# Transformer layer: gated linear attention, mLSTM, squared-ReLU feed-forward, adaptive modulation

A Trainium2 kernel in Tile, and a series of changes to it. Each change is traced through the code, then its result is given.

The kernel runs one layer over 512 tokens: modulation, input projections, four gated-linear-attention heads, four mLSTM heads, the output projection, a normalisation, a squared-ReLU feed-forward and a final normalisation. Each large matmul splits its operands into `hi` and `lo` tiles and sums three products in a PSUM bank, while weights stream through the `strm` pool in units of two K tiles. The Python generator `background` traces the bias matvecs and those of the `G1`, `SC2`, `SH2` and `G2` modulations piece by piece between the steps of the projection groups, so the place of its writes depends on how many steps have been taken. The pools `mix` and `ypool` hold the mixer's tiles and are released before `ff` opens. Tracked tile dependencies supply all semaphores, and slots are shared by tag.

## The inputs

The reference program's inputs, by name, type and shape:

~~~text
x: float32 [1, 512, 2048]
c: float32 [1, 2048]
w_ada: float32 [1, 2048, 12288]
b_ada: float32 [1, 12288]
w_in: float32 [1, 2048, 6168]
gla_w_alpha_up: float32 [1, 16, 512]
gla_b_alpha: float32 [1, 512]
gla_norm_g: float32 [1, 1024]
mlstm_conv_w: float32 [1, 4, 1024]
mlstm_conv_b: float32 [1, 1024]
mlstm_b_i: float32 [1, 4]
mlstm_b_f: float32 [1, 4]
mlstm_norm_g: float32 [1, 1024]
w_out: float32 [1, 2048, 2048]
ln1_g: float32 [1, 2048]
ln1_b: float32 [1, 2048]
w_ff1: float32 [1, 2048, 8192]
w_ff2: float32 [1, 8192, 2048]
ln2_g: float32 [1, 2048]
ln2_b: float32 [1, 2048]
~~~

## The kernel

This version passes the check below.

~~~python
import numpy as np
from contextlib import ExitStack
import concourse.bass as bass
import concourse.tile as tile
from concourse import mybir
from concourse.masks import make_identity
from concourse._compat import with_exitstack
F32 = mybir.dt.float32
F32R = mybir.dt.float32r
I32 = mybir.dt.int32
AF = mybir.ActivationFunctionType
ALU = mybir.AluOpType
PSUM = bass.MemoryType.PSUM
P = 128
S = 512
NT = S // P
D = 2048
KT = D // P
DFF = 4 * D
NH = 4
DV = 256
CB = 512
NCB = D // CB
ALPHA = 2.0 ** 0.25
EPS = 1e-5
HC = 8
RATE = 1.6
TB = 7
TAU = 16.0
QSCALE = 128.0 ** -0.5
GQ, GK, GV, GR, GA = 0, 512, 1024, 2048, 3072
MQ, MK, MV, MO, MI = 3088, 3600, 4112, 5136, 6160
SH1, SC1, G1, SH2, SC2, G2 = range(6)
@with_exitstack
def trunk_layer_kernel(
    ctx: ExitStack, tc: tile.TileContext,
    x, c, w_ada, b_ada, w_in, w_alpha, b_alpha, gla_g, conv_w, conv_b,
    b_i, b_f, ml_g, w_out, ln1_g, ln1_b, w_ff1, w_ff2, ln2_g, ln2_b, out,
):
    nc = tc.nc
    V, A, T, G = nc.vector, nc.scalar, nc.tensor, nc.gpsimd
    const = ctx.enter_context(tc.tile_pool(name="const", bufs=1))
    uy = ctx.enter_context(tc.tile_pool(name="uy", bufs=KT))
    strm = ctx.enter_context(tc.tile_pool(name="strm", bufs=3))
    ps = ctx.enter_context(tc.tile_pool(name="ps", bufs=6, space=PSUM))
    pa = ctx.enter_context(tc.tile_pool(name="pa", bufs=2, space=PSUM))
    def mm_bank(name):
        return ps.tile([P, CB], F32, tag="mm", name=name)
    def aux_bank(name):
        return pa.tile([P, CB], F32, tag="aux", name=name)
    ident = const.tile([P, P], F32, name="ident")
    make_identity(nc, ident)
    ones = const.tile([P, P], F32, name="ones")
    G.memset(ones, 1.0)
    neghalf = const.tile([P, 16], F32, name="neghalf")
    G.memset(neghalf, -0.5)
    rows_c = const.tile([KT, P], F32, name="rows_c")
    nc.sync.dma_start(rows_c, c.rearrange("o (j p) -> (o j) p", p=P))
    ctp = aux_bank("ctp")
    T.transpose(ctp[:, :KT], rows_c, ident[:KT, :KT])
    cs = const.tile([P, KT], F32, name="cs")
    A.activation(cs, ctp[:, :KT], AF.Silu)
    def load_cols(name, parts):
        n = sum(r for _, r in parts)
        rt = strm.tile([n, P], F32, tag="raw", bufs=4, name=name + "_r")
        at = 0
        for ap, r in parts:
            nc.scalar.dma_start(rt[at:at + r, :], ap)
            at += r
        tp = aux_bank(name + "_p")
        T.transpose(tp[:, :n], rt, ident[:n, :n])
        ct = const.tile([P, n], F32, name=name + "_c")
        V.tensor_copy(ct, tp[:, :n])
        return ct
    def rows(ap):
        return ap.rearrange("o (j p) -> (o j) p", p=P)
    cA = load_cols("cA", [(rows(b_ada), 96), (rows(b_alpha), 4), (rows(gla_g), 8)])
    cB = load_cols("cB", [(rows(conv_w[0:1]), 8), (rows(conv_w[1:2]), 8),
                          (rows(conv_w[2:3]), 8), (rows(conv_w[3:4]), 8),
                          (rows(conv_b), 8), (rows(ml_g), 8),
                          (rows(ln1_g), KT), (rows(ln1_b), KT)])
    bal_c, glg_c = cA[:, 96:100], cA[:, 100:108]
    cvw_c, cvb_c, mlg_c = cB[:, 0:32], cB[:, 32:40], cB[:, 40:48]
    l1g_c, l1b_c = cB[:, 48:64], cB[:, 64:80]
    mod = const.tile([P, 96], F32, name="mod")
    def split(hi, lo, src, eng=None):
        A.copy(hi, src)
        (eng or V).tensor_tensor(lo, src, hi, ALU.subtract)
    def raw_unit(src, r0, c0, n, name):
        raw = strm.tile([P, 2, CB], F32, tag="raw", bufs=4, name=name)
        nc.sync.dma_start(raw[:, :, :n],
                          src[r0:r0 + 2 * P, c0:c0 + n].rearrange("(t p) c -> p t c", p=P))
        return raw
    def w_unit(src, r0, c0, n, name, eng=None):
        raw = raw_unit(src, r0, c0, n, name + "r")
        hi = strm.tile([P, 2, CB], F32R, tag="hi", name=name + "h")
        lo = strm.tile([P, 2, CB], F32R, tag="lo", name=name + "l")
        split(hi[:, :, :n], lo[:, :, :n], raw[:, :, :n], eng)
        return hi, lo
    def matvec(src, c0, scal, name):
        acc = strm.tile([P, CB], F32, tag="aacc", bufs=2, name=name)
        for kp in range(KT // 2):
            raw = raw_unit(src, kp * 2 * P, c0, CB, f"{name}_{kp}")
            for t in range(2):
                k = 2 * kp + t
                if k == 0:
                    V.tensor_scalar(acc, raw[:, t, :], scal(0), None, ALU.mult)
                else:
                    V.scalar_tensor_tensor(acc, raw[:, t, :], scal(k), acc, ALU.mult, ALU.add)
            yield
        return acc
    def to_cols(acc, name):
        mp = aux_bank(name)
        for i in range(4):
            T.matmul(mp[:, i:i + 1], lhsT=acc[:, i * P:(i + 1) * P], rhs=ones[:, 0:1],
                     start=True, stop=True)
        return mp[:, :4]
    def ada_block(v, b):
        acc = yield from matvec(w_ada, v * D + b * CB, lambda k: cs[:, k:k + 1], f"wa{v}_{b}")
        o = v * KT + b * 4
        V.tensor_tensor(mod[:, o:o + 4], to_cols(acc, f"mp{v}_{b}"), cA[:, o:o + 4], ALU.add)
        if v in (SC1, SC2):
            V.tensor_scalar(mod[:, o:o + 4], mod[:, o:o + 4], 1.0, None, ALU.add)
        yield
    def modc(v, k):
        return mod[:, v * KT + k:v * KT + k + 1]
    bqk = const.tile([P, 8], F32, name="bqk")
    gv_bias, mods_done = [], []
    def background():
        for i, c0 in enumerate((GQ, GK)):
            acc = yield from matvec(w_in, c0, lambda k: modc(SH1, k), f"bqk{i}")
            V.tensor_copy(bqk[:, 4 * i:4 * i + 4], to_cols(acc, f"bqkp{i}"))
        acc = yield from matvec(w_in, GV, lambda k: modc(SH1, k), "bgv")
        bb = aux_bank("bgvp")
        T.matmul(bb, lhsT=ones, rhs=acc, start=True, stop=True)
        for tt in range(NT):
            o = gv[tt][:, 0:2, 0:DV]
            V.tensor_tensor(o, o, bb.rearrange("p (h d) -> p h d", d=DV), ALU.add)
        gv_bias.append(True)
        yield
        for v in (G1, SC2, SH2, G2):
            for b in range(NCB):
                yield from ada_block(v, b)
            if v == SH2:
                mods_done.append(True)
    bg = background()
    def bg_step(n=1):
        for _ in range(n):
            next(bg, None)
    credit = [0.0]
    def bg1(kp):
        credit[0] += RATE
        n = int(credit[0])
        credit[0] -= n
        bg_step(n)
    def bg2(kp):
        bg_step(3)
    u_hi, u_lo = [None] * KT, [None] * KT
    def uy_tiles(k, name):
        h = uy.tile([P, S], F32R, tag="h", name=f"{name}h{k}")
        l = uy.tile([P, S], F32R, tag="l", name=f"{name}l{k}")
        return h, l
    def mm_T(bank, whi, wlo, t, j, k, act, last, tk=slice(0, S)):
        uh, ul = act[0][k][:, tk], act[1][k][:, tk]
        sl = slice(j * P, (j + 1) * P)
        T.matmul(bank, lhsT=whi[:, t, sl], rhs=uh, start=k == 0, stop=False)
        T.matmul(bank, lhsT=whi[:, t, sl], rhs=ul, start=False, stop=False)
        T.matmul(bank, lhsT=wlo[:, t, sl], rhs=uh, start=False, stop=k == last)
    def mm_N(bank, whi, wlo, t, tt, k, act, last):
        uh, ul = act[0][k], act[1][k]
        sl = slice(tt * P, (tt + 1) * P)
        T.matmul(bank, lhsT=uh[:, sl], rhs=whi[:, t, :], start=k == 0, stop=False)
        T.matmul(bank, lhsT=uh[:, sl], rhs=wlo[:, t, :], start=False, stop=False)
        T.matmul(bank, lhsT=ul[:, sl], rhs=whi[:, t, :], start=False, stop=k == last)
    def group_T(src, c0, name, act, step=None, n=CB, banks=None, tk=slice(0, S)):
        banks = banks or [mm_bank(f"{name}b{j}") for j in range(n // P)]
        for kp in range(KT // 2):
            hi, lo = w_unit(src, kp * 2 * P, c0, n, f"{name}w{kp}")
            for j in range(n // P):
                for t in range(2):
                    mm_T(banks[j][:, tk], hi, lo, t, j, 2 * kp + t, act, KT - 1, tk)
            if step:
                step(kp)
        return banks
    def group_N(src, r0, c0, nk, name, act, step=None, tts=range(NT)):
        banks = {tt: mm_bank(f"{name}b{tt}") for tt in tts}
        for kp in range(nk // 2):
            hi, lo = w_unit(src, r0 + kp * 2 * P, c0, CB, f"{name}w{kp}")
            for tt in tts:
                for t in range(2):
                    mm_N(banks[tt], hi, lo, t, tt, 2 * kp + t, act, nk - 1)
            if step:
                step(kp)
        return banks
    ypool = tc.alloc_tile_pool(name="ypool", bufs=NT)
    mix = tc.alloc_tile_pool(name="mix", bufs=1)
    def tt2k(name, shape=(P, S)):
        return mix.tile(list(shape), F32, tag="t", bufs=TB, name=name)
    gq, gk = [], []
    first = [(GQ, 512), (GK, 256)]
    fbanks = [mm_bank(f"f{j}") for j in range(6)]
    act_u = (u_hi, u_lo)
    xr = x.rearrange("(t p) d -> p t d", p=P)
    xbs = []
    def u_tile(k, name, shift):
        xb = xbs[k // 4]
        i = k % 4
        tp = aux_bank(f"{name}p{k}")
        for t in range(NT):
            T.transpose(tp[:, t * P:(t + 1) * P], xb[:, t, i * P:(i + 1) * P], ident)
        uf = tt2k(f"{name}f{k}")
        if shift:
            A.activation(uf, tp, AF.Identity, bias=modc(SH1, k), scale=modc(SC1, k))
        else:
            A.activation(uf, tp, AF.Copy, scale=modc(SC1, k))
        u_hi[k], u_lo[k] = uy_tiles(k, name)
        split(u_hi[k], u_lo[k], uf)
    for b in range(NCB):
        xb = ypool.tile([P, NT, CB], F32, tag="y", name=f"xb{b}")
        nc.sync.dma_start(xb, xr[:, :, b * CB:(b + 1) * CB])
        xbs.append(xb)
        for _ in ada_block(SC1, b):
            pass
        for i in range(4):
            u_tile(4 * b + i, "xs", False)
        for kp in (2 * b, 2 * b + 1):
            jb = 0
            for c0, n in first:
                hi, lo = w_unit(w_in, kp * 2 * P, c0, n, f"f{c0}_{kp}", G)
                for j in range(n // P):
                    for t in range(2):
                        mm_T(fbanks[jb + j], hi, lo, t, j, 2 * kp + t, act_u, KT - 1)
                jb += n // P
    def shifts():
        for b in range(NCB):
            yield from ada_block(SH1, b)
    sh = shifts()
    def sh_step(kp):
        for _ in range(3):
            next(sh, None)
    def evac_qk(bank, name, scale=None, pad=0):
        o = mix.tile([P, 516], F32, tag="qk", bufs=8, name=name)
        if pad:
            G.memset(o[:, 0:pad], 0.0)
        if scale is None:
            A.copy(o[:, pad:pad + S], bank)
        else:
            A.activation(o[:, pad:pad + S], bank, AF.Copy, scale=scale)
        return o
    for h in range(NH):
        gq.append(evac_qk(fbanks[h], f"gq{h}"))
    for h in range(2):
        gk.append(evac_qk(fbanks[4 + h], f"gk{h}"))
    for j, bk in enumerate(group_T(w_in, GK + 256, "gk", act_u, sh_step, 256)):
        gk.append(evac_qk(bk, f"gk{2 + j}"))
    def v_tiles(name):
        vt = [mix.tile([P, NH, 258], F32, tag="v", bufs=NT, name=f"{name}{t}") for t in range(NT)]
        for t in vt:
            G.memset(t[:, :, 256:258], 1.0)
        return vt
    def proj_v(c0, name, vt, gs, step):
        for g in gs:
            banks = group_N(w_in, 0, c0 + g * CB, KT, f"{name}{g}", act_u, step)
            for tt in range(NT):
                A.copy(vt[tt][:, 2 * g:2 * g + 2, 0:DV],
                       banks[tt].rearrange("p (h d) -> p h d", d=DV))
    gv = v_tiles("gv")
    proj_v(GV, "gv", gv, (0,), sh_step)
    for _ in sh:
        pass
    for k in range(KT):
        u_tile(k, "u", True)
    wg = strm.tile([P, 2, CB], F32, tag="raw", bufs=4, name="wg")
    wgr = wg.rearrange("p a b -> p (a b)")[:, :KT * 24].rearrange("p (k c) -> p k c", c=24)
    with nc.allow_non_contiguous_dma(reason="narrow gate columns"):
        nc.scalar.dma_start(wgr[:, :, 0:16], w_in[:, GA:GA + 16].rearrange("(k p) c -> p k c", p=P))
        nc.scalar.dma_start(wgr[:, :, 16:24], w_in[:, MI:MI + 8].rearrange("(k p) c -> p k c", p=P))
    gbank = mm_bank("gates")
    for half in range(2):
        ghi = strm.tile([P, 8, P], F32R, tag="hi", name=f"ghi{half}")
        glo = strm.tile([P, 8, P], F32R, tag="lo", name=f"glo{half}")
        G.memset(ghi.bitcast(F32), 0.0)
        G.memset(glo.bitcast(F32), 0.0)
        ks = slice(half * 8, half * 8 + 8)
        for a, b_, o in ((0, 16, 0), (16, 20, 32), (20, 24, 64)):
            split(ghi[:, :, o:o + b_ - a], glo[:, :, o:o + b_ - a], wgr[:, ks, a:b_])
        for k in range(8):
            mm_T(gbank, ghi, glo, k, 0, half * 8 + k, act_u, KT - 1)
    gall = mix.tile([P, S], F32, tag="row", bufs=3, name="gall")
    A.copy(gall, gbank)
    gaT = gall[:16]
    wal = mix.tile([16, S], F32, tag="row", bufs=3, name="wal")
    nc.scalar.dma_start(wal, w_alpha)
    bif = mix.tile([NH, 2], F32, name="bif")
    with nc.allow_non_contiguous_dma(reason="eight values"):
        nc.scalar.dma_start(bif[:, 0:1], b_i.rearrange("o h -> h o"))
        nc.scalar.dma_start(bif[:, 1:2], b_f.rearrange("o h -> h o"))
    proj_v(GV, "gv", gv, (1,), bg2)
    while not gv_bias:
        bg_step()
    y = [ypool.tile([P, D], F32, tag="y", name=f"y{t}") for t in range(NT)]
    maskbig = const.tile([P, P], F32, name="maskbig")
    G.memset(maskbig, 0.0)
    G.affine_select(out=maskbig, in_=maskbig, pattern=[[1, P]], compare_op=ALU.is_ge,
                    fill=1e30, base=0, channel_multiplier=-1)
    keep = const.tile([P, P], I32, name="keep")
    keepf = tt2k("keepf", (P, P))
    G.affine_select(out=keepf, in_=ones, pattern=[[1, P]], compare_op=ALU.is_ge,
                    fill=0.0, base=0, channel_multiplier=-1)
    V.tensor_copy(keep, keepf)
    sTb = []
    for i in range(2):
        z = const.tile([P, P], F32, name=f"sT{i}")
        G.memset(z, 0.0)
        sTb.append(z)
    def log_sigmoid(z, name, shape=(P, S)):
        e = tt2k(name + "e", shape)
        A.activation(e, z, AF.Abs)
        A.activation(e, e, AF.Exp, scale=-1.0)
        A.activation(e, e, AF.Ln, bias=1.0)
        o = tt2k(name + "o", shape)
        V.scalar_tensor_tensor(o, z, 0.0, e, ALU.min, ALU.subtract)
        return o
    gss = mix.tile([P, NH, NT], F32, name="gss")
    grs = mix.tile([P, NH, NT], F32, name="grs")
    def gla_head(h):
        zb = aux_bank(f"z{h}")
        T.matmul(zb, lhsT=wal[:, h * P:(h + 1) * P], rhs=gaT, start=True, stop=True)
        z = tt2k(f"gz{h}")
        V.tensor_scalar(z, zb, bal_c[:, h:h + 1], None, ALU.add)
        la = log_sigmoid(z, f"gl{h}")
        V.tensor_scalar(la, la, 1.0 / TAU, None, ALU.mult)
        c64, c128 = tt2k(f"c64_{h}"), tt2k(f"c128_{h}")
        for n in range(8):
            sl = slice(n * 64, n * 64 + 64)
            V.tensor_tensor_scan(c64[:, sl], ones[:, :64], la[:, sl], 0.0, ALU.mult, ALU.add)
        for n in range(NT):
            sl = slice(n * P, n * P + P)
            V.tensor_tensor_scan(c128[:, sl], ones, la[:, sl], 0.0, ALU.mult, ALU.add)
        q, k = gq[h][:, :S], gk[h][:, :S]
        V.tensor_scalar(q, q, bqk[:, h:h + 1], QSCALE, ALU.add, ALU.mult)
        V.tensor_scalar(k, k, bqk[:, 4 + h:5 + h], None, ALU.add)
        q1, k2 = tt2k(f"q1_{h}"), tt2k(f"k2_{h}")
        k3 = mix.tile([P, NT, 64], F32, tag="k3", bufs=2, name=f"k3_{h}")
        A.activation(q1, c64, AF.Exp)
        A.activation(k2, c64, AF.Exp, scale=-1.0)
        dec = mix.tile([P, NT], F32, tag="dec", bufs=2, name=f"dec{h}")
        A.activation(dec, c128[:, P - 1::P], AF.Exp)
        for n in range(NT):
            A.activation(k3[:, n, :], c64[:, n * P:n * P + 64], AF.Exp, scale=-1.0,
                         bias=c64[:, n * P + 63:n * P + 64])
        V.tensor_tensor(q1, q1, q, ALU.mult)
        V.tensor_tensor(k2, k2, k, ALU.mult)
        V.tensor_tensor(k3, k3, k.rearrange("p (n c) -> p n c", c=P)[:, :, 0:64], ALU.mult)
        e5 = tt2k(f"e5_{h}")
        for n in range(NT):
            sl = slice(n * P, n * P + P)
            A.activation(e5[:, sl], c128[:, sl], AF.Exp, scale=-1.0,
                         bias=c128[:, n * P + P - 1:n * P + P])
        A.activation(c128, c128, AF.Exp)
        q4, k5 = c128, e5
        V.tensor_tensor(k5, e5, k, ALU.mult)
        V.tensor_tensor(q4, c128, q, ALU.mult)
        st = mix.tile([P, 258], F32, tag="st", bufs=4, name=f"gS{h}")
        for n in range(NT):
            sl = slice(n * P, n * P + P)
            sp = aux_bank(f"gs{h}_{n}")
            T.matmul(sp[:, :P], lhsT=k2[:, sl], rhs=q1[:, sl], start=True, stop=True)
            T.matmul(sp[:64, 64:P], lhsT=k3[:, n, :], rhs=q1[:, n * P + 64:n * P + P],
                     start=True, stop=True)
            sT = sTb[(h * NT + n) % 2]
            V.copy_predicated(sT, keep, sp[:, :P])
            v = gv[n][:, h, :DV]
            ob = aux_bank(f"go{h}_{n}")
            T.matmul(ob[:, :DV], lhsT=sT, rhs=v, start=True, stop=n == 0)
            if n:
                T.matmul(ob[:, :DV], lhsT=q4[:, sl], rhs=st[:, :DV], start=False, stop=True)
            yo = y[n][:, h * DV:(h + 1) * DV]
            A.copy(yo, ob[:, :DV])
            A.activation(ob[:, :DV], yo, AF.Square, accum_out=gss[:, h, n:n + 1])
            if n < NT - 1:
                kp = aux_bank(f"gkT{h}_{n}")
                T.transpose(kp[:, :P], k5[:, sl], ident)
                kn = mix.tile([P, P], F32, tag="kn", bufs=2, name=f"gkn{h}_{n}")
                V.tensor_copy(kn, kp[:, :P])
                sb = aux_bank(f"gd{h}_{n}")
                T.matmul(sb[:, :DV], lhsT=kn, rhs=v, start=True, stop=True)
                if n == 0:
                    V.tensor_copy(st[:, :DV], sb[:, :DV])
                else:
                    V.scalar_tensor_tensor(st[:, :DV], st[:, :DV], dec[:, n:n + 1], sb[:, :DV],
                                           ALU.mult, ALU.add)
        V.tensor_scalar(gss[:, h], gss[:, h], 1.0 / DV, EPS, ALU.mult, ALU.add)
        G.tensor_tensor(grs[:, h], gss[:, h], neghalf[:, :NT], ALU.pow)
    for h in range(NH):
        gla_head(h)
    mi, mf = tt2k("mi", (NH, S)), tt2k("mf", (NH, S))
    A.copy(mi, gall[32:36])
    A.copy(mf, gall[64:68])
    V.tensor_scalar(mi, mi, bif[:, 0:1], None, ALU.add)
    V.tensor_scalar(mf, mf, bif[:, 1:2], None, ALU.add)
    lf = log_sigmoid(mf, "lf", (NH, S))
    gc = tt2k("gc", (NH, S))
    for n in range(NT):
        sl = slice(n * P, n * P + P)
        V.tensor_tensor_scan(gc[:, sl], ones[:NH], lf[:, sl], 0.0, ALU.mult, ALU.add)
    V.tensor_tensor(mi, mi, gc, ALU.subtract)
    mrow = mix.tile([NH, S], F32, tag="row", bufs=3, name="mrow")
    wrow = mix.tile([NH, S], F32, tag="row", bufs=3, name="wrow")
    mprev = mix.tile([NH, NT], F32, name="mprev")
    V.memset(mprev[:, 0:1], 0.0)
    for n in range(NT):
        sl = slice(n * P, n * P + P)
        e = n * P + P - 1
        V.tensor_tensor_scan(mrow[:, sl], mi[:, sl], mi[:, sl], mprev[:, n:n + 1],
                             ALU.max, ALU.max)
        if n < NT - 1:
            V.tensor_tensor(mprev[:, n + 1:n + 2], gc[:, e:e + 1], mrow[:, e:e + 1], ALU.add)
        A.activation(wrow[:, sl], mrow[:, sl], AF.Exp, scale=-1.0, bias=mprev[:, n:n + 1])
    V.tensor_tensor(gc, gc, mrow, ALU.add)
    A.activation(gc, gc, AF.Exp, scale=-1.0)
    acol = mix.tile([P, NT, NH], F32, name="acol")
    ecol = mix.tile([P, NT, NH], F32, name="ecol")
    for src, dst, nm in ((mi, acol, "a"), (gc, ecol, "e")):
        tp = aux_bank("tp" + nm)
        for n in range(NT):
            T.transpose(tp[:, n * NH:(n + 1) * NH], src[:, n * P:n * P + P], ident[:NH, :NH])
        V.tensor_copy(dst, tp[:, :NT * NH].rearrange("p (n h) -> p n h", h=NH))
    sel = mix.tile([NH, NH, P], F32, tag="row", bufs=3, name="sel")
    for h in range(NH):
        G.affine_select(out=sel[:, h, :], in_=ones[:NH], pattern=[[0, P]],
                        compare_op=ALU.is_equal, fill=0.0, base=-h, channel_multiplier=1)
    mqk = []
    for g, c0 in enumerate((MQ, MK)):
        banks = group_T(w_in, c0, f"mqk{g}", act_u, bg1)
        for h in range(NH):
            i = g * NH + h
            xp = evac_qk(banks[h], f"mx{i}", pad=3)
            o = tt2k(f"cv{i}")
            V.tensor_scalar(o, xp[:, 0:S], cvw_c[:, i:i + 1], cvb_c[:, i:i + 1],
                            ALU.mult, ALU.add)
            for j in range(1, 4):
                V.scalar_tensor_tensor(o, xp[:, j:j + S], cvw_c[:, j * 8 + i:j * 8 + i + 1], o,
                                       ALU.mult, ALU.add)
            A.activation(xp[:, 0:S], o, AF.Silu)
            mqk.append(xp)
    mv = v_tiles("mv")
    proj_v(MV, "mv", mv, (0, 1), bg1)
    def mlstm_head(h):
        mb = aux_bank(f"mb{h}")
        T.matmul(mb, lhsT=sel[:, h, :], rhs=mrow, start=True, stop=True)
        mbc = tt2k(f"mbc{h}")
        A.copy(mbc, mb)
        wb = aux_bank(f"wb{h}")
        T.matmul(wb, lhsT=sel[:, h, :], rhs=wrow, start=True, stop=True)
        q, k = mqk[h], mqk[NH + h][:, :S]
        wl = mix.tile([P, NT], F32, tag="wl", bufs=2, name=f"wl{h}")
        V.tensor_copy(wl, wb[:, P - 1::P])
        qw = tt2k(f"qw{h}")
        V.scalar_tensor_tensor(qw, q[:, :S], QSCALE, wb, ALU.mult, ALU.mult)
        wk = mix.tile([P, NT], F32, tag="wk", bufs=2, name=f"wk{h}")
        V.tensor_tensor(wk, acol[:, :, h], mbc[:, P - 1::P], ALU.subtract)
        A.activation(wk, wk, AF.Exp)
        wt = tt2k(f"wt{h}")
        for n in range(NT):
            sl = slice(n * P, n * P + P)
            V.scalar_tensor_tensor(wt[:, sl], mbc[:, sl], acol[:, n, h:h + 1], maskbig,
                                   ALU.subtract, ALU.max)
        A.activation(wt, wt, AF.Exp, scale=-1.0)
        st = mix.tile([P, 258], F32, tag="st", bufs=4, name=f"mC{h}")
        hst = mix.tile([P, NT, 6], F32, tag="hst", bufs=2, name=f"hst{h}")
        hmv = mix.tile([P, NT, 2], F32, tag="hmv", bufs=2, name=f"hmv{h}")
        for n in range(NT):
            sl = slice(n * P, n * P + P)
            sp = aux_bank(f"ms{h}_{n}")
            T.matmul(sp[:, :P], lhsT=k[:, sl], rhs=q[:, sl], start=True, stop=True)
            sT = mix.tile([P, P], F32, tag="msT", bufs=2, name=f"msT{h}_{n}")
            V.scalar_tensor_tensor(sT, sp[:, :P], QSCALE, wt[:, sl], ALU.mult, ALU.mult)
            v = mv[n][:, h, 0:DV + 1]
            ob = aux_bank(f"mo{h}_{n}")
            T.matmul(ob[:, :DV + 1], lhsT=sT, rhs=v, start=True, stop=n == 0)
            if n:
                T.matmul(ob[:, :DV + 1], lhsT=qw[:, sl], rhs=st[:, :DV + 1],
                         start=False, stop=True)
            dd = mix.tile([P, 1], F32, tag="dd", bufs=2, name=f"dd{h}_{n}")
            V.tensor_scalar(dd, ob[:, DV:DV + 1], -1.0, ecol[:, n, h:h + 1],
                            ALU.mult, ALU.max)
            V.tensor_tensor(dd, dd, ob[:, DV:DV + 1], ALU.max)
            V.reciprocal(dd, dd)
            yo = y[n][:, 1024 + h * DV:1024 + (h + 1) * DV]
            V.tensor_scalar(yo, ob[:, :DV], dd, None, ALU.mult)
            V.bn_stats(hst[:, n, :], yo)
            V.bn_aggr(hmv[:, n, :], hst[:, n, :])
            if n < NT - 1:
                kp = aux_bank(f"mkT{h}_{n}")
                T.transpose(kp[:, :P], k[:, sl], ident)
                kn = mix.tile([P, P], F32, tag="kn", bufs=2, name=f"mkn{h}_{n}")
                V.tensor_scalar(kn, kp[:, :P], wk[:, n:n + 1], None, ALU.mult)
                sb = aux_bank(f"md{h}_{n}")
                T.matmul(sb[:, :DV + 1], lhsT=kn, rhs=v, start=True, stop=True)
                if n == 0:
                    V.tensor_copy(st[:, :DV + 1], sb[:, :DV + 1])
                else:
                    V.scalar_tensor_tensor(st[:, :DV + 1], st[:, :DV + 1], wl[:, n:n + 1],
                                           sb[:, :DV + 1], ALU.mult, ALU.add)
        hr = mix.tile([P, NT], F32, tag="hr", bufs=2, name=f"hr{h}")
        V.tensor_scalar(hr, hmv[:, :, 1], EPS, None, ALU.add)
        G.tensor_tensor(hr, hr, neghalf[:, :NT], ALU.pow)
        for n in range(NT):
            yo = y[n][:, 1024 + h * DV:1024 + (h + 1) * DV]
            V.tensor_scalar(yo, yo, hmv[:, n, 0:1], hr[:, n:n + 1], ALU.subtract, ALU.mult)
    for h in range(NH):
        mlstm_head(h)
    for g in range(2):
        banks = group_N(w_in, 0, GR + g * CB, KT, f"gr{g}", act_u, bg1)
        for tt in range(NT):
            sg = tt2k(f"sr{g}_{tt}")
            A.activation(sg, banks[tt], AF.Silu)
            for i in range(2):
                h = 2 * g + i
                yo = y[tt][:, h * DV:(h + 1) * DV]
                V.scalar_tensor_tensor(yo, yo, grs[:, h, tt:tt + 1], sg[:, i * DV:(i + 1) * DV],
                                       ALU.mult, ALU.mult)
    y_hi, y_lo = [None] * KT, [None] * KT
    def yT(k):
        tp = aux_bank(f"yT{k}")
        for t in range(NT):
            T.transpose(tp[:, t * P:(t + 1) * P], y[t][:, k * P:(k + 1) * P], ident)
        gcol = glg_c[:, k:k + 1] if k < 8 else mlg_c[:, k - 8:k - 7]
        y_hi[k], y_lo[k] = uy_tiles(k, "y")
        A.activation(y_hi[k], tp, AF.Copy, scale=gcol)
        V.scalar_tensor_tensor(y_lo[k], tp, gcol, y_hi[k], ALU.mult, ALU.subtract)
    def mo_step(kp):
        bg1(kp)
        if kp % 2 == 1:
            for k in range(2 * kp - 2, 2 * kp + 2):
                if k < 12:
                    yT(k)
    for g in range(2):
        banks = group_N(w_in, 0, MO + g * CB, KT, f"mo{g}", act_u, mo_step if g else bg1)
        for tt in range(NT):
            sg = tt2k(f"so{g}_{tt}")
            A.activation(sg, banks[tt], AF.Sigmoid)
            yo = y[tt][:, 1024 + g * CB:1024 + (g + 1) * CB]
            V.tensor_tensor(yo, yo, sg, ALU.mult)
    for k in range(12, KT):
        yT(k)
    mix.release()
    ypool.release()
    ff = ctx.enter_context(tc.tile_pool(name="ff", bufs=1))
    def bcast_row(col0, name):
        o = ff.tile([P, D], F32, tag="gbc", name=name)
        for b in range(NCB):
            bk = aux_bank(f"{name}{b}")
            for i in range(4):
                k = 4 * b + i
                dg = ff.tile([P, P], F32, tag="dg", bufs=2, name=f"{name}d{k}")
                V.tensor_scalar(dg, ident, mod[:, col0 + k:col0 + k + 1], None, ALU.mult)
                T.matmul(bk[:, i * P:(i + 1) * P], lhsT=ones, rhs=dg, start=True, stop=True)
            A.copy(o[:, b * CB:(b + 1) * CB], bk)
        return o
    def layer_stats(st, name):
        mv_ = ff.tile([P, 2], F32, tag="lmv", bufs=4, name=name + "mv")
        V.bn_aggr(mv_, st)
        rs = ff.tile([P, 1], F32, tag="lrs", bufs=4, name=name + "rs")
        V.tensor_scalar(rs, mv_[:, 1:2], EPS, None, ALU.add)
        G.tensor_tensor(rs, rs, neghalf[:, :1], ALU.pow)
        return mv_[:, 0:1], rs
    g1b = bcast_row(G1 * KT, "g1b")
    z = [ff.tile([P, D], F32, tag="z", bufs=NT, name=f"z{t}") for t in range(NT)]
    st1 = [ff.tile([P, NCB, 6], F32, tag="lst", bufs=NT, name=f"st1_{t}") for t in range(NT)]
    for t in range(NT):
        nc.scalar.dma_start(z[t], x[t * P:(t + 1) * P, :])
    ab = ff.tile([P, 2, KT], F32, name="ab")
    v_hi, v_lo = [None] * KT, [None] * KT
    def out_proj(b, tts):
        cs_ = slice(b * CB, (b + 1) * CB)
        banks = group_N(w_out, 0, b * CB, KT, f"wo{b}_{tts[0]}", (y_hi, y_lo), bg1, tts)
        for tt in tts:
            tmp = ff.tile([P, CB], F32, tag="tmp", bufs=3, name=f"ot{b}_{tt}")
            V.tensor_tensor(tmp, banks[tt], g1b[:, cs_], ALU.mult)
            V.scalar_tensor_tensor(z[tt][:, cs_], z[tt][:, cs_], ALPHA, tmp, ALU.mult, ALU.add)
            V.bn_stats(st1[tt][:, b, :], z[tt][:, cs_])
    def norm1(tts):
        for t in tts:
            mu, rs = layer_stats(st1[t], f"l1_{t}")
            V.tensor_scalar(z[t], z[t], mu, rs, ALU.subtract, ALU.mult)
        tk = slice(tts[0] * P, (tts[-1] + 1) * P)
        n = len(tts) * P
        for k in range(KT):
            tp = aux_bank(f"zT{tts[0]}_{k}")
            for i, t in enumerate(tts):
                T.transpose(tp[:, i * P:(i + 1) * P], z[t][:, k * P:(k + 1) * P], ident)
            uf = ff.tile([P, CB], F32, tag="tmp", bufs=3, name=f"u2f{tts[0]}_{k}")
            A.activation(uf[:, :n], tp[:, :n], AF.Identity, bias=ab[:, 1, k:k + 1],
                         scale=ab[:, 0, k:k + 1])
            if v_hi[k] is None:
                v_hi[k], v_lo[k] = uy_tiles(k, "v")
            split(v_hi[k][:, tk], v_lo[k][:, tk], uf[:, :n])
        return tk
    for b in range(NCB - 1):
        out_proj(b, list(range(NT)))
    out_proj(NCB - 1, [0, 1])
    while not mods_done:
        bg_step()
    V.tensor_tensor(ab[:, 0], l1g_c, mod[:, SC2 * KT:(SC2 + 1) * KT], ALU.mult)
    V.tensor_tensor(ab[:, 1], l1b_c, mod[:, SC2 * KT:(SC2 + 1) * KT], ALU.mult)
    V.tensor_tensor(ab[:, 1], ab[:, 1], mod[:, SH2 * KT:(SH2 + 1) * KT], ALU.add)
    out_proj(NCB - 1, [2, 3])
    for _ in bg:
        pass
    def ln_rows(g_ap, b_ap, b, name):
        gb = strm.tile([P, 2, CB], F32, tag="raw", bufs=4, name=name)
        for i, ap in enumerate((g_ap, b_ap)):
            nc.sync.dma_start(gb[:, i, :], ap[0:1, b * CB:(b + 1) * CB].broadcast_to([P, CB]))
        return gb
    def x2_block(b):
        cs_ = slice(b * CB, (b + 1) * CB)
        gb = ln_rows(ln1_g, ln1_b, b, f"ln1r{b}")
        for t in range(NT):
            V.tensor_tensor(z[t][:, cs_], z[t][:, cs_], gb[:, 0, :], ALU.mult)
            V.tensor_tensor(z[t][:, cs_], z[t][:, cs_], gb[:, 1, :], ALU.add)
    act_v = (v_hi, v_lo)
    def evac_h(bank, ft, h_hi, h_lo):
        r = ff.tile([P, S], F32, tag="tmp", bufs=3, name=f"r{ft}")
        A.activation(r, bank, AF.Relu)
        hh = ff.tile([P, S], F32R, tag="hh", bufs=HC, name=f"hh{ft}")
        hl = ff.tile([P, S], F32R, tag="hl", bufs=HC, name=f"hl{ft}")
        V.tensor_tensor(r, r, r, ALU.mult)
        split(hh, hl, r)
        h_hi.append(hh)
        h_lo.append(hl)
    def ff1(ft0, nt, h_hi, h_lo):
        for g in range(nt // 4):
            ft = ft0 + 4 * g
            banks = group_T(w_ff1, ft * P, f"f1_{ft}", act_v)
            for j in range(4):
                evac_h(banks[j], ft + j, h_hi, h_lo)
    st2 = [ff.tile([P, NCB, 6], F32, tag="lst", bufs=NT, name=f"st2_{t}") for t in range(NT)]
    def add_ff2(bank, tt, b, first, last):
        cs_ = slice(b * CB, (b + 1) * CB)
        tmp = ff.tile([P, CB], F32, tag="tmp", bufs=3, name=f"ft{tt}_{b}")
        zs = z[tt][:, cs_]
        V.tensor_tensor(tmp, bank, g2b[:, cs_], ALU.mult)
        V.scalar_tensor_tensor(zs, zs, ALPHA if first else 1.0, tmp, ALU.mult, ALU.add)
        if last:
            V.bn_stats(st2[tt][:, b, :], zs)
    def ff2(ft0, nt, h_hi, h_lo):
        for b in range(NCB):
            banks = group_N(w_ff2, ft0 * P, b * CB, nt, f"f2_{ft0}_{b}", (h_hi, h_lo))
            for tt in range(NT):
                add_ff2(banks[tt], tt, b, ft0 == 0, False)
    h_hi, h_lo = [], []
    tk = norm1([0, 1])
    banks = group_T(w_ff1, 0, "f1a", act_v, tk=tk)
    tk = norm1([2, 3])
    group_T(w_ff1, 0, "f1b", act_v, banks=banks, tk=tk)
    for j in range(4):
        evac_h(banks[j], j, h_hi, h_lo)
    g2b = bcast_row(G2 * KT, "g2b")
    ff1(4, 4, h_hi, h_lo)
    for b in range(NCB):
        x2_block(b)
    ff2(0, HC, h_hi, h_lo)
    NF = DFF // P
    for ft in range(HC, NF - HC, HC):
        h_hi, h_lo = [], []
        ff1(ft, HC, h_hi, h_lo)
        ff2(ft, HC, h_hi, h_lo)
    h_hi, h_lo = [], []
    ff1(NF - 8, 8, h_hi, h_lo)
    ff2(NF - 8, 4, h_hi[:4], h_lo[:4])
    w2 = {}
    for b in range(NCB):
        for i in range(2):
            raw = raw_unit(w_ff2, (NF - 4 + 2 * i) * P, b * CB, CB, f"wl{b}_{i}")
            for t in range(2):
                w2[b, 2 * i + t] = uy_tiles(f"{b}_{2 * i + t}", "wl")
                split(*w2[b, 2 * i + t], raw[:, t, :])
    gbs = [ln_rows(ln2_g, ln2_b, b, f"ln2r{b}") for b in range(NCB)]
    for t in range(NT):
        sl = slice(t * P, (t + 1) * P)
        for b in range(NCB):
            bank = mm_bank(f"fl{t}_{b}")
            for k in range(4):
                wh, wl_ = w2[b, k]
                hh, hl = h_hi[4 + k][:, sl], h_lo[4 + k][:, sl]
                T.matmul(bank, lhsT=hh, rhs=wh, start=k == 0, stop=False)
                T.matmul(bank, lhsT=hh, rhs=wl_, start=False, stop=False)
                T.matmul(bank, lhsT=hl, rhs=wh, start=False, stop=k == 3)
            add_ff2(bank, t, b, False, True)
        mu, rs = layer_stats(st2[t], f"l2_{t}")
        for b in range(NCB):
            cs_ = slice(b * CB, (b + 1) * CB)
            zs = z[t][:, cs_]
            V.scalar_tensor_tensor(zs, zs, mu, gbs[b][:, 0, :], ALU.subtract, ALU.mult)
            V.scalar_tensor_tensor(zs, zs, rs, gbs[b][:, 1, :], ALU.mult, ALU.add)
            nc.sync.dma_start(out[t * P:(t + 1) * P, cs_], zs)
_INS = ["x", "c", "w_ada", "b_ada", "w_in", "gla_w_alpha_up", "gla_b_alpha", "gla_norm_g",
        "mlstm_conv_w", "mlstm_conv_b", "mlstm_b_i", "mlstm_b_f", "mlstm_norm_g", "w_out",
        "ln1_g", "ln1_b", "w_ff1", "w_ff2", "ln2_g", "ln2_b"]
_DROP = ("x", "w_ada", "w_in", "gla_w_alpha_up", "mlstm_conv_w", "w_out", "w_ff1", "w_ff2")
def kernel(**inputs):
    import concourse.bacc as bacc
    from concourse.bass_utils import run_bass_kernel_spmd
    nc = bacc.Bacc("TRN2", target_bir_lowering=False, num_devices=1)
    arrays, args = {}, []
    for name in _INS:
        a = np.ascontiguousarray(inputs[name])
        if name in _DROP:
            a = a.reshape(a.shape[1:])
        arrays[f"in_{name}_dram"] = a
        args.append(nc.dram_tensor(f"in_{name}_dram", a.shape, mybir.dt.from_np(a.dtype),
                                   kind="ExternalInput").ap())
    args.append(nc.dram_tensor("out_0_dram", (S, D), F32, kind="ExternalOutput").ap())
    with tile.TileContext(nc) as tc:
        trunk_layer_kernel(tc, *args)
    r = run_bass_kernel_spmd(nc, [arrays], core_ids=[0])
    return r.results[0]["out_0_dram"].reshape(1, S, D)
~~~

## The check

Each version is built for the chip and then run in the instruction-level simulator with its race detector on. The run must end, and the outputs must be finite and agree with the reference within bounds. A version can fail by a data race (a PSUM bank conflict among them), a semaphore race, a deadlock, NaN or inf, wrong values, a read of memory that it has not written, or a refusal by the build. The simulator fills memory that was never written with NaN and refuses most reads of bytes that still belong to an earlier tile. Tile gives a tile its slot at its first write; tiles of one tag take their slots in the order in which the code first writes them, while other ready work may be reordered; a deadlock over slots is found when the kernel is built.

## Change 1, to the kernel above

~~~diff
--- before.py
+++ after.py
@@ -24,7 +24,7 @@
 ALPHA = 2.0 ** 0.25
 EPS = 1e-5
 HC = 8
-RATE = 1.6
+RATE = 1.3
 TB = 7
 TAU = 16.0
 QSCALE = 128.0 ** -0.5
@@ -147,12 +147,8 @@
     def bg_step(n=1):
         for _ in range(n):
             next(bg, None)
-    credit = [0.0]
     def bg1(kp):
-        credit[0] += RATE
-        n = int(credit[0])
-        credit[0] -= n
-        bg_step(n)
+        bg_step()
     def bg2(kp):
         bg_step(3)
     u_hi, u_lo = [None] * KT, [None] * KT
~~~

The change lowers `RATE` to 1.3 and replaces the credit arithmetic in `bg1` with one plain `bg_step()` per call, so `background` advances one step for each `kp`. Two things are to be checked: whether every `G1` column of `mod` is written before `bcast_row` reads it for `g1b`, and whether the `SC2` and `SH2` columns are all written before `ab` is computed from them.

`matvec` yields `KT // 2` = 8 times, so the two `bqk` matvecs and `bgv` take 24 steps of `background`, and the step that sets `gv_bias` is the 25th. Each `ada_block` takes 9 steps and writes its four columns of `mod` on the ninth, so `G1` is complete at step 25 + 36 = 61. The `bg2` calls make 24 steps and `while not gv_bias:` makes one. The `mqk`, `mv`, `gr` and `mo` groups then call `bg1` 16 times each, at one step per call. `g1b = bcast_row(G1 * KT, "g1b")` is traced after 25 + 64 = 89 steps, so every `G1` column is written before it.

`SC2` is complete at step 97 and `SH2` at step 133. The four `out_proj` calls before `ab` add 32 steps, which gives 121. `while not mods_done:` then keeps stepping, and `mods_done.append(True)` is reached in step 134, after the last `SH2` block wrote its columns. All reads by `ab` follow those writes in the code, and the tracked dependencies order them.

Verdict: it passes the check.

Result: the version passed the check.

## Change 2, on top of change 1

~~~diff
--- before.py
+++ after.py
@@ -125,7 +125,7 @@
     def modc(v, k):
         return mod[:, v * KT + k:v * KT + k + 1]
     bqk = const.tile([P, 8], F32, name="bqk")
-    gv_bias, mods_done = [], []
+    gv_bias = []
     def background():
         for i, c0 in enumerate((GQ, GK)):
             acc = yield from matvec(w_in, c0, lambda k: modc(SH1, k), f"bqk{i}")
@@ -141,8 +141,6 @@
         for v in (G1, SC2, SH2, G2):
             for b in range(NCB):
                 yield from ada_block(v, b)
-            if v == SH2:
-                mods_done.append(True)
     bg = background()
     def bg_step(n=1):
         for _ in range(n):
@@ -527,7 +525,7 @@
         A.activation(y_hi[k], tp, AF.Copy, scale=gcol)
         V.scalar_tensor_tensor(y_lo[k], tp, gcol, y_hi[k], ALU.mult, ALU.subtract)
     def mo_step(kp):
-        bg1(kp)
+        bg_step()
         if kp % 2 == 1:
             for k in range(2 * kp - 2, 2 * kp + 2):
                 if k < 12:
@@ -597,8 +595,6 @@
     for b in range(NCB - 1):
         out_proj(b, list(range(NT)))
     out_proj(NCB - 1, [0, 1])
-    while not mods_done:
-        bg_step()
     V.tensor_tensor(ab[:, 0], l1g_c, mod[:, SC2 * KT:(SC2 + 1) * KT], ALU.mult)
     V.tensor_tensor(ab[:, 1], l1b_c, mod[:, SC2 * KT:(SC2 + 1) * KT], ALU.mult)
     V.tensor_tensor(ab[:, 1], ab[:, 1], mod[:, SH2 * KT:(SH2 + 1) * KT], ALU.add)
~~~

The change removes `mods_done` together with the loop that stepped `background` until it was set, and makes `mo_step` call `bg_step()` directly. Two things are to be checked: whether the steps taken up to `out_proj(NCB - 1, [0, 1])` write every `SC2` and `SH2` column of `mod` that `ab` reads, and whether all `G1` columns are written before `bcast_row` builds `g1b`.

A `matvec` yields 8 times and an `ada_block` 9 times, with its four `mod` columns written on the ninth step. After 25 steps for the biases, `G1` is complete at step 61, `SC2` at 97 and `SH2` at 133. The steps taken are 24 from `bg2` and one from `while not gv_bias:`, then one for each `kp` of the eight groups `mqk`, `mv`, `gr` and `mo`, which is 64, and 32 from the four `out_proj` calls up to `out_proj(NCB - 1, [0, 1])`. The sum is 121.

Step 121 is 24 steps into `SH2`: blocks 0 and 1 took 18, and block 2 has had 6 of its 9. The `SC2` columns are written, but the last eight of the sixteen `SH2` columns, 56 to 63 of `mod`, are not. The third `ab` line adds `mod[:, SH2 * KT:(SH2 + 1) * KT]`, all sixteen, and the background writes to the rest are traced later.

`g1b` is built at step 89, past 61, so the `G1` columns hold. The read of unwritten `SH2` columns decides.

Verdict: it reads memory that it has not written, or goes out of bounds.

Result: the version read memory that it had not written, or went out of bounds.

~~~text
RuntimeError: Attempt to read data for sbuf tensor mod_106 (id: 15) accessed memory that's partially uninitialized
~~~

## Change 3, to the kernel above

~~~diff
--- before.py
+++ after.py
@@ -24,7 +24,7 @@
 ALPHA = 2.0 ** 0.25
 EPS = 1e-5
 HC = 8
-RATE = 1.6
+RATE = 1.3
 TB = 7
 TAU = 16.0
 QSCALE = 128.0 ** -0.5
@@ -531,7 +531,7 @@
         A.activation(y_hi[k], tp, AF.Copy, scale=gcol)
         V.scalar_tensor_tensor(y_lo[k], tp, gcol, y_hi[k], ALU.mult, ALU.subtract)
     def mo_step(kp):
-        bg1(kp)
+        bg_step()
         if kp % 2 == 1:
             for k in range(2 * kp - 2, 2 * kp + 2):
                 if k < 12:
@@ -601,8 +601,6 @@
     for b in range(NCB - 1):
         out_proj(b, list(range(NT)))
     out_proj(NCB - 1, [0, 1])
-    while not mods_done:
-        bg_step()
     V.tensor_tensor(ab[:, 0], l1g_c, mod[:, SC2 * KT:(SC2 + 1) * KT], ALU.mult)
     V.tensor_tensor(ab[:, 1], l1b_c, mod[:, SC2 * KT:(SC2 + 1) * KT], ALU.mult)
     V.tensor_tensor(ab[:, 1], ab[:, 1], mod[:, SH2 * KT:(SH2 + 1) * KT], ALU.add)
~~~

The change lowers `RATE` to 1.3, makes `mo_step` take one background step per call, and removes the loop that stepped `background` until `mods_done` was set. Two things are to be checked: whether the remaining steps write every `SC2` and `SH2` column of `mod` before `ab` reads them, and whether all `G1` columns are written before `bcast_row` builds `g1b`.

Each `matvec` yields 8 times and each `ada_block` 9, with its `mod` columns written on the ninth step. The biases end at step 25, `G1` at 61, `SC2` at 97 and `SH2` at 133. Up to `ab`, `bg2` and the `gv_bias` loop make 25 steps. `bg1` is called 16 times each in `mqk`, `mv` and `gr`, 8 times in the first `mo` group and 32 times in four `out_proj` calls: 88 calls at 1.3 are 114.4, so 114 whole steps with 0.4 left in `credit`, far from any rounding edge. `mo_step` adds 8. The total is 147, past 133, so all `SC2` and `SH2` columns are written before `ab` with no loop to wait for them.

Before `g1b`, `bg1` has been called 56 times, which is 72.8, so 72 steps. With 25 and the 8 of `mo_step` that gives 105, past 61, so `bcast_row` finds all sixteen `G1` columns written. `for _ in bg:` still runs `G2` to its end before `g2b`.

Verdict: it passes the check.

Result: the version passed the check.

## Change 4, on top of change 1

~~~diff
--- before.py
+++ after.py
@@ -24,7 +24,6 @@
 ALPHA = 2.0 ** 0.25
 EPS = 1e-5
 HC = 8
-RATE = 1.3
 TB = 7
 TAU = 16.0
 QSCALE = 128.0 ** -0.5
@@ -125,7 +124,7 @@
     def modc(v, k):
         return mod[:, v * KT + k:v * KT + k + 1]
     bqk = const.tile([P, 8], F32, name="bqk")
-    gv_bias, mods_done = [], []
+    gv_bias = []
     def background():
         for i, c0 in enumerate((GQ, GK)):
             acc = yield from matvec(w_in, c0, lambda k: modc(SH1, k), f"bqk{i}")
@@ -141,8 +140,6 @@
         for v in (G1, SC2, SH2, G2):
             for b in range(NCB):
                 yield from ada_block(v, b)
-            if v == SH2:
-                mods_done.append(True)
     bg = background()
     def bg_step(n=1):
         for _ in range(n):
@@ -282,9 +279,13 @@
             split(ghi[:, :, o:o + b_ - a], glo[:, :, o:o + b_ - a], wgr[:, ks, a:b_])
         for k in range(8):
             mm_T(gbank, ghi, glo, k, 0, half * 8 + k, act_u, KT - 1)
-    gall = mix.tile([P, S], F32, tag="row", bufs=3, name="gall")
-    A.copy(gall, gbank)
-    gaT = gall[:16]
+    def gate_T(r0, n, name, tag):
+        o = mix.tile([n, S], F32, tag=tag, bufs=TB if tag == "t" else 3, name=name)
+        A.copy(o, gbank[r0:r0 + n])
+        return o
+    gaT = gate_T(0, 16, "gaT", "row")
+    mi = gate_T(32, 4, "miT", "gi")
+    mf = gate_T(64, 4, "mfT", "gi")
     wal = mix.tile([16, S], F32, tag="row", bufs=3, name="wal")
     nc.scalar.dma_start(wal, w_alpha)
     bif = mix.tile([NH, 2], F32, name="bif")
@@ -390,9 +391,6 @@
         G.tensor_tensor(grs[:, h], gss[:, h], neghalf[:, :NT], ALU.pow)
     for h in range(NH):
         gla_head(h)
-    mi, mf = tt2k("mi", (NH, S)), tt2k("mf", (NH, S))
-    A.copy(mi, gall[32:36])
-    A.copy(mf, gall[64:68])
     V.tensor_scalar(mi, mi, bif[:, 0:1], None, ALU.add)
     V.tensor_scalar(mf, mf, bif[:, 1:2], None, ALU.add)
     lf = log_sigmoid(mf, "lf", (NH, S))
@@ -527,7 +525,7 @@
         A.activation(y_hi[k], tp, AF.Copy, scale=gcol)
         V.scalar_tensor_tensor(y_lo[k], tp, gcol, y_hi[k], ALU.mult, ALU.subtract)
     def mo_step(kp):
-        bg1(kp)
+        bg_step()
         if kp % 2 == 1:
             for k in range(2 * kp - 2, 2 * kp + 2):
                 if k < 12:
@@ -597,8 +595,6 @@
     for b in range(NCB - 1):
         out_proj(b, list(range(NT)))
     out_proj(NCB - 1, [0, 1])
-    while not mods_done:
-        bg_step()
     V.tensor_tensor(ab[:, 0], l1g_c, mod[:, SC2 * KT:(SC2 + 1) * KT], ALU.mult)
     V.tensor_tensor(ab[:, 1], l1b_c, mod[:, SC2 * KT:(SC2 + 1) * KT], ALU.mult)
     V.tensor_tensor(ab[:, 1], ab[:, 1], mod[:, SH2 * KT:(SH2 + 1) * KT], ALU.add)
~~~

The change removes `RATE`, `mods_done` and its draining loop, has `mo_step` call `bg_step()`, and replaces `gall` with three `gate_T` copies from `gbank`. Two things are to be checked: whether `mi` and `mf` keep their gate rows in tag `gi` from the copy until their last read, and whether every `SC2` and `SH2` column of `mod` is written before `ab` reads it.

`miT` and `mfT` are the only tiles of tag `gi`, and `gate_T` gives that tag 3 slots, so both keep their rows until the transposes and `log_sigmoid` read them. The tag is new to `mix`, though, and costs 3 × 2048 = 6144 bytes per partition. The older tags, padded to 32 bytes, take 7 × 2048 for `t`, 8 × 2080 for `qk`, 4 × 4128 for `v`, 3 × 2048 for `row`, 4 × 1056 for `st`, 2048 for `k3`, 1024 each for `kn` and `msT`, and 896 for the small tiles: 61.375 KiB. With `gi` the pool needs 67.375 KiB.

Beside it stand `uy` with 64 KiB, `strm` with 44, `ypool` with 32 and `const` with over 4.7. The Trainium skill's SBUF page leaves about 208 KiB usable, so under 63.3 remain and `mix` does not fit.

For `mod`, 25 + 64 + 32 = 121 steps precede `ab`, while `SH2` is complete at step 133. Those unwritten columns are a second fault, but only execution reads them, and pool placement fails first, in the build.

Verdict: the build refuses it.

Result: the version was refused by the build.

~~~text
ValueError: Not enough space for pool "mix" with 67.375 kb per partition, max_allocated=0 in MemoryType.SB. There was 63.0625 kb per partition left
  Pool allocated at kernel.py:189
  line 709, in kernel: trunk_layer_kernel(tc, *args)
~~~

## Change 5, on top of change 1

~~~diff
--- before.py
+++ after.py
@@ -125,7 +125,7 @@
     def modc(v, k):
         return mod[:, v * KT + k:v * KT + k + 1]
     bqk = const.tile([P, 8], F32, name="bqk")
-    gv_bias, mods_done = [], []
+    gv_bias = []
     def background():
         for i, c0 in enumerate((GQ, GK)):
             acc = yield from matvec(w_in, c0, lambda k: modc(SH1, k), f"bqk{i}")
@@ -141,8 +141,6 @@
         for v in (G1, SC2, SH2, G2):
             for b in range(NCB):
                 yield from ada_block(v, b)
-            if v == SH2:
-                mods_done.append(True)
     bg = background()
     def bg_step(n=1):
         for _ in range(n):
@@ -282,9 +280,13 @@
             split(ghi[:, :, o:o + b_ - a], glo[:, :, o:o + b_ - a], wgr[:, ks, a:b_])
         for k in range(8):
             mm_T(gbank, ghi, glo, k, 0, half * 8 + k, act_u, KT - 1)
-    gall = mix.tile([P, S], F32, tag="row", bufs=3, name="gall")
-    A.copy(gall, gbank)
-    gaT = gall[:16]
+    def gate_T(r0, n, name, tag):
+        o = mix.tile([n, S], F32, tag=tag, bufs=TB if tag == "t" else 3, name=name)
+        A.copy(o, gbank[r0:r0 + n])
+        return o
+    gaT = gate_T(0, 16, "gaT", "row")
+    mi = gate_T(32, 4, "miT", "gi")
+    mf = gate_T(64, 4, "mfT", "gi")
     wal = mix.tile([16, S], F32, tag="row", bufs=3, name="wal")
     nc.scalar.dma_start(wal, w_alpha)
     bif = mix.tile([NH, 2], F32, name="bif")
@@ -390,9 +392,6 @@
         G.tensor_tensor(grs[:, h], gss[:, h], neghalf[:, :NT], ALU.pow)
     for h in range(NH):
         gla_head(h)
-    mi, mf = tt2k("mi", (NH, S)), tt2k("mf", (NH, S))
-    A.copy(mi, gall[32:36])
-    A.copy(mf, gall[64:68])
     V.tensor_scalar(mi, mi, bif[:, 0:1], None, ALU.add)
     V.tensor_scalar(mf, mf, bif[:, 1:2], None, ALU.add)
     lf = log_sigmoid(mf, "lf", (NH, S))
@@ -527,7 +526,7 @@
         A.activation(y_hi[k], tp, AF.Copy, scale=gcol)
         V.scalar_tensor_tensor(y_lo[k], tp, gcol, y_hi[k], ALU.mult, ALU.subtract)
     def mo_step(kp):
-        bg1(kp)
+        bg_step()
         if kp % 2 == 1:
             for k in range(2 * kp - 2, 2 * kp + 2):
                 if k < 12:
@@ -597,8 +596,6 @@
     for b in range(NCB - 1):
         out_proj(b, list(range(NT)))
     out_proj(NCB - 1, [0, 1])
-    while not mods_done:
-        bg_step()
     V.tensor_tensor(ab[:, 0], l1g_c, mod[:, SC2 * KT:(SC2 + 1) * KT], ALU.mult)
     V.tensor_tensor(ab[:, 1], l1b_c, mod[:, SC2 * KT:(SC2 + 1) * KT], ALU.mult)
     V.tensor_tensor(ab[:, 1], ab[:, 1], mod[:, SH2 * KT:(SH2 + 1) * KT], ALU.add)
~~~

The change drops `mods_done` and the loop that waited on it, calls `bg_step()` in `mo_step`, and copies the gate rows from `gbank` through `gate_T` instead of `gall`. Two things are to be checked: whether all `SC2` and `SH2` columns of `mod` are written before `ab` reads them, and whether the `row` and `gi` tags have a slot for each tile at its first write.

Before `ab`, `background` has had 25 steps through `gv_bias`, 64 from the eight `mqk`, `mv`, `gr` and `mo` groups and 32 from four `out_proj` calls: 121. At 9 steps per `ada_block`, `SC2` is complete at 97 but `SH2` only at 133, so eight `SH2` columns are unwritten at the read. That fault shows only when the simulator executes it.

In `row`, `gaT`, `wal` and `mrow` fill three slots, and `wrow` and `sel` reuse those of `gaT` and `wal` after the last `zb` matmul. `gi` has 3 slots for two tiles. Those counts suffice, but the slots need bytes. `mix` without `gi` takes 61.375 KiB per partition: `t` 14336 bytes, `qk` 16640, `v` 16512, `row` 6144, `st` 4224, `k3` 2048, `kn` and `msT` 2048 together, small tiles 896. `gi` adds 6144, giving 67.375.

`uy` holds 64 KiB, `strm` 44, `ypool` 32 and `const` over 4.7. Of the roughly 208 KiB that the Trainium skill's SBUF page calls usable, under 63.3 remain, so the build cannot place `mix`.

Verdict: the build refuses it.

Result: the version was refused by the build.

~~~text
ValueError: Not enough space for pool "mix" with 67.375 kb per partition, max_allocated=0 in MemoryType.SB. There was 63.0625 kb per partition left
  Pool allocated at kernel.py:190
  line 710, in kernel: trunk_layer_kernel(tc, *args)
~~~
